# A change to a kernel

A Trainium2 kernel in raw Bass. Each change is traced through the code before it is run; then its result is given, and at the end why.

## The inputs

From the reference program:

~~~python
D_MODEL = 1024
BATCH = 1
SEQ = 512
DEPTH = 2
N_MEM = 256
EPS = 1e-6
POOL_WINDOWS = (2, 4, 8, 16)
POOL_MAX_W = max(POOL_WINDOWS)
POOL_GROUPS = len(POOL_WINDOWS)
POOL_WIDTH = D_MODEL // 2
POOL_GROUP_DIM = POOL_WIDTH // POOL_GROUPS
SGU_WIDTH = D_MODEL // 2
SGU_GROUPS = 4
SGU_GROUP_DIM = SGU_WIDTH // SGU_GROUPS
SGU_CHUNK = 128
EVEN_IN = POOL_WIDTH + 2 * SGU_WIDTH
DIL_HEADS = 8
DIL_HEAD_DIM = 64
DIL_WIDTH = DIL_HEADS * DIL_HEAD_DIM
DIL_PAIRS = ((128, 1), (512, 4), (2048, 16))
DIL_BLOCK = 128
ROPE_THETA = 500000.0
ROPE_DIM = DIL_HEAD_DIM // 4
RET_HEADS = 4
RET_HEAD_DIM = 128
RET_WIDTH = RET_HEADS * RET_HEAD_DIM
RET_CHUNK = 128
RET_THETA = 10000.0
ODD_SIZES = (DIL_WIDTH, DIL_WIDTH, DIL_WIDTH, RET_WIDTH, RET_WIDTH, RET_WIDTH, RET_WIDTH)
ODD_IN = sum(ODD_SIZES)
XATTN_HEADS = 4
XATTN_HEAD_DIM = D_MODEL // XATTN_HEADS
D_FF = -(-8 * D_MODEL // (3 * 256)) * 256
N_EVEN = (DEPTH + 1) // 2
N_ODD = DEPTH // 2
_drawn_inputs = setup_inputs
def setup_inputs(seed: int = 0) -> dict:
    key = jax.random.key(seed)
    ks = iter(jax.random.split(key, 32))
    f32 = jnp.float32
    def normal(shape, fan_in):
        return jax.random.normal(next(ks), shape, f32) * (fan_in ** -0.5)
    def gain(shape):
        return 1.0 + 0.02 * jax.random.normal(next(ks), shape, f32)
    return {
        "x": jax.random.normal(next(ks), (BATCH, SEQ, D_MODEL), f32),
        "mem": jax.random.normal(next(ks), (BATCH, N_MEM, D_MODEL), f32),
        "even_mix_norm": gain((N_EVEN, D_MODEL)),
        "even_w_in": normal((N_EVEN, D_MODEL, EVEN_IN), D_MODEL),
        "pool_w": normal((N_EVEN, POOL_GROUPS, POOL_GROUP_DIM, POOL_GROUP_DIM), POOL_GROUP_DIM),
        "pool_scale": gain((N_EVEN, POOL_WIDTH)),
        "sgu_norm": gain((N_EVEN, SGU_WIDTH)),
        "sgu_w": normal((N_EVEN, SGU_GROUPS, SGU_CHUNK, SGU_CHUNK), SGU_CHUNK),
        "sgu_b": gain((N_EVEN, SGU_GROUPS, SGU_CHUNK)),
        "even_w_out": normal((N_EVEN, POOL_WIDTH + SGU_WIDTH, D_MODEL), POOL_WIDTH + SGU_WIDTH),
        "odd_mix_norm": gain((N_ODD, D_MODEL)),
        "odd_w_in": normal((N_ODD, D_MODEL, ODD_IN), D_MODEL),
        "odd_w_out": normal((N_ODD, DIL_WIDTH + RET_WIDTH, D_MODEL), DIL_WIDTH + RET_WIDTH),
        "xattn_norm": gain((DEPTH, D_MODEL)),
        "mem_norm": gain((DEPTH, D_MODEL)),
        "xattn_wq": normal((DEPTH, D_MODEL, D_MODEL), D_MODEL),
        "xattn_wkv": normal((DEPTH, D_MODEL, 2 * D_MODEL), D_MODEL),
        "xattn_wo": normal((DEPTH, D_MODEL, D_MODEL), D_MODEL),
        "ffn_norm": gain((DEPTH, D_MODEL)),
        "ffn_w_gate_up": normal((DEPTH, D_MODEL, 2 * D_FF), D_MODEL),
        "ffn_w_down": normal((DEPTH, D_FF, D_MODEL), D_FF),
        "final_norm": gain((D_MODEL,)),
    }
def setup_inputs(seed=0):
    import zlib
    import numpy as np
    out = dict(_drawn_inputs(seed))
    spreads = {}
    factors = {'even_mix_norm': 3.057,
     'pool_scale': 4.463,
     'sgu_norm': 8.0,
     'sgu_b': 6.559,
     'odd_mix_norm': 4.555,
     'xattn_norm': 8.0,
     'mem_norm': 8.0,
     'ffn_norm': 3.24,
     'final_norm': 2.754}
    for name, (base, spread) in spreads.items():
        noise = np.random.default_rng([zlib.crc32(name.encode()), seed]).standard_normal(out[name].shape)
        drawn = base * np.exp(spread * noise) if base else spread * noise
        out[name] = __import__('jax').numpy.asarray(drawn.astype(out[name].dtype))
    for name, factor in factors.items():
        out[name] = (out[name] * factor).astype(out[name].dtype)
    return out
~~~

## The kernel

This version passes the check below. Parts that the changes do not touch are left out, as marked.

~~~python
from contextlib import ExitStack
import numpy as np
import concourse.bass as bass
from concourse import mybir
F32 = mybir.dt.float32
F32R = mybir.dt.float32r
ACT = mybir.ActivationFunctionType
ALU = mybir.AluOpType
AX = mybir.AxisListType
P = 128
D = 1024
S = 512
M = 256
KT = D // P
# ... lines 15 to 19 left out
LAYERS = 2
RING = 4
# ... lines 22 to 31 left out
PLAIN = 4
# ... lines 33 to 40 left out
FOLDS = KT // 2
# ... lines 42 to 45 left out
FOLD_SUM = {6: 1, 5: 0, 3: 2}
PLAIN_K = 16
# ... lines 48 to 62 left out
STEP_B = {1: 0, 7: 1, 6: 2, 2: 3, 4: 4, 5: 5, 3: 6}
# ... lines 64 to 76 left out
TURNED = 5
X_ORDER = (("xs", 0), ("xs", 1), ("xt", 0), ("xs", 2), ("xt", 1), ("xs", 3), ("xt", 2), ("xt", 3))
def aux_plan():
    who, at = [], {}
    def add(name, s):
        at[name] = len(who)
# ... lines 83 to 85 left out
    for layer in range(LAYERS):
# ... lines 87 to 118 left out
def program(nc, d):
    who, aux_at = aux_plan()
    with ExitStack() as ctx:
        def sem(name):
            return ctx.enter_context(nc.semaphore(name))
        def fixed(name, shape, dt=F32):
            return ctx.enter_context(nc.sbuf_tensor(name, shape, dt))
        base = (nc.sbuf_base + 31) // 32 * 32
        fixed("arena", [P, 136 * 256])
        def at(name, kib, shape, dt=F32):
            return nc.alloc_sbuf_tensor_at(name, shape, dt, offset=int(base + kib * 1024))
# ... lines 130 to 139 stand in the diff
        un = at("un", 12, [P, KT, S])
        uf_hi = at("uf_hi", 32, [P, KT, S], F32R)
        uf_lo = at("uf_lo", 48, [P, KT, S], F32R)
        s_f = [at(f"s_f{e}", 68 - 12 * e, [P, 3, S]) for e in range(2)]
# ... lines 144 to 195 left out
        hT = fixed("hT", [P, KT, S])
# ... lines 197 to 200 left out
        tmp = fixed("tmp", [P, 4, S])
        copy_1, copy_u, copy_7 = tmp[:, 2, 0:S // 2], tmp[:, 2, S // 2:S], tmp[:, 3, 0:S // 2]
# ... lines 203 to 209 left out
        sqsum = fixed("sqsum", [P, S])
        rstd_row = fixed("rstd_row", [P, S])
# ... lines 212 to 261 left out
        sq_ready = sem("sq_ready")
        sq_added = sem("sq_added")
# ... lines 264 to 304 left out
        fb_ready = sem("fb_ready")
        fbhi_ready = sem("fbhi_ready")
        fblo_ready = sem("fblo_ready")
        pre_in = sem("pre_in")
        third_in = sem("third_in")
# ... lines 310 to 315 stand in the diff
        fcopied = sem("fcopied")
        fquarter_ready = sem("fquarter_ready")
        fold_added = sem("fold_added")
        act_ready = sem("act_ready")
# ... lines 320 to 324 left out
        dve_step = sem("dve_step")
# ... lines 326 to 342 left out
        def slot_free(eng, n, i=None):
            ends, count = used[n]
            eng.wait_ge(fold_done if ends == "fold" else product_done if ends is None else acc_done if ends else unit_used,
# ... lines 346 to 418 left out
        def half(e):
            return slice(e * (S // 2), (e + 1) * (S // 2))
        def act_hi_tiles(k, n=1):
            return act_hi[:, k - PLAIN_K:k - PLAIN_K + n, :]
        def order_of(layer, i):
            return LAST_ORDER if (layer, i) == (LAYERS - 1, FOLDS - 1) else FOLD_ORDER
        def fold_at(layer, i, m):
            return 7 * (FOLDS * layer + i) + order_of(layer, i).index(m) + 1
        def fold_copy_at(layer, i, m):
            return 3 * (FOLDS * layer + i) + {1: 1, 7: 2, 6: 3}[m]
        def fold_quarter_at(layer, i, c):
            order = (11, 21, 22) if (layer, i) == (LAYERS - 1, FOLDS - 1) else (11, 22, 21)
            return 3 * (FOLDS * layer + i) + order.index(c) + 1
        def folded(layer, i):
            return 3 * (FOLDS * layer + i + 1)
        short = {F_UNIT[layer] + F_DN + j for layer in range(LAYERS) for j in range(KT)}
        def unit_cols(n):
            return slice(0, DFF - 2 * UW if n in short else UW)
        def plain_unit(layer, j):
            return F_UNIT[layer] + F_DN + j
        def fold_unit(layer, i, m=1):
            return F_UNIT[layer] + F_FOLD + 4 * i + FOLD_UNIT[m]
        def fold_number(layer, i):
            return FOLDS * layer + i
# ... lines 443 to 446 left out
        def mid_at(layer, i):
            return (FOLDS - 1) * layer + i
        def fold_bank(layer, i, m):
            e = {2: 2, 4: 1, 7: 1}.get(m, 0)
# ... lines 451 to 458 stand in the diff
            if m in (7, 5, 6):
                return fb_f[:, (7, 5, 6).index(m), :, :]
            k, c = fold_half(m)
# ... lines 462 to 475 stand in the diff
                for e in range(per):
                    mid[0] += e < per - 1
                    used.append((e == per - 1, t + j + 1 if e == per - 1 else mid[0]))
        def cols_used(t, tiles):
# ... lines 480 to 492 left out
        for layer in range(LAYERS):
# ... lines 494 to 522 left out
        def _(sp):
# ... lines 524 to 544 left out
            parts = [(out_f0[:, 0:4, :], 1, 0), (out_f0[:, 4:8, :], 2, 4), (out_f1[:, 0:2, :], 3, 8), (out_f1[:, 2:3, :], 4, 10)]
# ... lines 546 to 556 left out
        def _(act):
            def split(n, i=None):
# ... lines 559 to 565 left out
                act.activation(w_hi[:, s, c], raw[:, s, c], ACT.Copy).then_inc(hi_ready, 1)
            def residual(norm, j, gcol, t):
                act.wait_ge(acc_drained, t + 1)
                dst = sqsum[:, :] if j == 0 else tmp[:, j % 2, :]
                if j >= 3:
                    act.wait_ge(sq_added, (KT - 1) * (norm - 1) + j - 2)
                act.activation(dst, hT[:, j, :], ACT.Square).then_inc(sq_ready, 1)
                if gcol is not None:
                    dst = uf_hi if norm in (2, 5) else u_hi
# ... lines 575 to 583 left out
            def kv_hi_parts(layer, n):
                for o in kv_split_due(layer, n):
                    j = kv_tile_of(layer, o)
                    act.wait_ge(acc_drained, KV_ACC[layer] + o + 1)
                    act.activation(kv_tile(j, xk_hi, xv_hi), kv_tile(j, xk, xv), ACT.Copy).then_inc(kvhi_ready, 1)
            def y_hi_part(j, src, scale=1.0):
                act.activation(y_hi[:, j, :], src, ACT.Copy, scale=scale).then_inc(part_hi, 1)
# ... lines 591 to 594 left out
            def half_split(j, e):
                c = slice(e * (UW // 2), (e + 1) * (UW // 2))
                act.wait_ge(raw_in[j] if e else first_in[j], 16)
                act.activation(w_hi[:, j, c], raw[:, j, c], ACT.Copy).then_inc(hi_ready if e else first_hi, 1)
# ... lines 599 to 612 left out
            for j in range(KT):
# ... lines 614 to 627 left out
                if j >= 4:
                    q = j - 4
                    act.dma_start(hT[:, 2 * q:2 * q + 2, :], d["x_t"][:, 2 * q:2 * q + 2, :]).then_inc(x_in[q], 16)
# ... lines 631 to 680 left out
            def cross_attention(layer):
# ... lines 682 to 690 left out
                def turned(h):
                    for k in range(MT):
                        t = aux_at["xt", layer, h] + k
                        act.wait_ge(aux_done, t + 1)
                        act.activation(xpt_hi[:, h % 2, k, :], auxs[t % 4][:, :], ACT.Copy).then_inc(pthi_ready, 1)
                def parts(h):
# ... lines 697 to 700 left out
                def q_hi_part(j):
                    act.wait_ge(acc_drained, a0 + A_Q + j + 1)
                    act.activation(y_hi[:, j, :], xq[:, j, :], ACT.Copy).then_inc(qhi_ready, 1)
# ... lines 704 to 723 left out
            def ffn(layer):
# ... lines 725 to 733 left out
                def b_hi_part(m):
# ... lines 735 to 738 left out
                    act.activation(b_hi[:, STEP_B[m], :, :], b_raw(m), ACT.Copy).then_inc(bhi_ready, 1)
                def pair_hi(q):
# ... lines 741 to 748 left out
                    act.activation(pair_cols(w_hi, layer, q), pair_cols(raw, layer, q), ACT.Copy).then_inc(hi_ready, 2)
                def sum_hi(q):
# ... lines 751 to 754 left out
                    act.activation(s_hi[q % 2][:, b, :], s_f[q % 2][:, b, :], ACT.Copy).then_inc(shi_ready, 1)
                def copy_product(q, m):
# ... lines 757 to 759 left out
                    act.activation(pair_copy(q, m), bank_a(q)[:, :] if merged(q, m) else region_e(q) if m == 7 else region_a(q),
                                   ACT.Copy).then_inc(copied, 1)
                def low_copy(q):
# ... lines 763 to 765 left out
                    act.activation(pair_low, bank_a(q)[:, half(1)], ACT.Copy).then_inc(low_copied, 1)
                def gate_first(q):
                    act.wait_ge(quarter_ready, quarter_at(layer, q, 11))
                    act.activation(tmp[:, 0, half(0)], tmp[:, 0, half(0)], ACT.Silu).then_inc(gate_ready, 1)
# ... lines 770 to 772 left out
                def gate_second(q):
                    if q >= FIRST:
                        act.wait_ge(twelve_ready, low_at(layer, q))
                        src = tmp[:, 0, half(1)]
                    else:
                        act.wait_ge(product_done, product_at(layer, q, 3))
                        src = region_a(q)
                    act.activation(tmp[:, 0, half(1)], src, ACT.Silu).then_inc(gate_ready, 1)
                def act_hi_part(c):
# ... lines 782 to 785 left out
                    act.activation(act_hi_tiles(2 * c, 2), act_f[:, 2 * c:2 * c + 2, :], ACT.Copy).then_inc(ahi_ready, 1)
                def fold_b_hi(m):
# ... lines 788 to 792 left out
                    act.activation(fold_high(m), fold_raw(m), ACT.Copy).then_inc(fbhi_ready, 1)
                def fold_hi_part(i, m):
# ... lines 795 to 799 left out
                    act.activation(w_hi[:, n % RING, :], raw[:, n % RING, :], ACT.Copy).then_inc(hi_ready, 1)
                def fold_sum_hi(i, m):
                    if i:
                        act.wait_ge(fold_done, fold_at(layer, i - 1, m))
# ... lines 804 to 807 left out
                    elif m == 5 and i == 0:
                        act.wait_ge(pre_in, 32 * (layer + 1))
                    else:
                        act.wait_ge(lo_ready, fold_unit(layer, i, 4 if m == 3 else 7) + 1)
                    src = {6: t_mid, 5: t_pre, 3: t_last[:, :]}[m]
                    act.activation(t_hi[:, FOLD_SUM[m], :], src, ACT.Copy).then_inc(fshi_ready, 1)
# ... lines 814 to 829 stand in the diff
                        act.wait_ge(fold_done, fold_at(layer, FOLDS - 1, 5))
                    act.activation(u_hi[:, j, :], hT[:, j, :], ACT.Copy, scale=vecs[:, C_ODD + j:C_ODD + j + 1])\
                        .then_inc(uhi_ready, 1)
                for f in range(PLAIN):
# ... lines 834 to 856 left out
                for q in range(PAIRS):
# ... lines 858 to 860 left out
                    elif q % 2:
# ... lines 862 to 903 left out
                for i in range(FOLDS):
# ... lines 905 to 911 left out
                    elif layer == 0:
# ... lines 913 to 922 left out
                    elif layer == 0:
# ... lines 924 to 929 left out
                    elif layer == 0:
# ... lines 931 to 936 left out
                if layer == LAYERS - 1:
                    last_square(KT - 2, 0, 1)
                    last_square(KT - 1, 0, 2)
                    last_square(KT - 1, 1, 3)
                    last_square(KT - 2, 1, 5)
# ... lines 942 to 948 stand in the diff
                act.wait_ge(aux_free_v, freed_v(aux_at["out"] + TURNED - 1))
                act.wait_ge(rstd_ready, ROUND[6] + 2)
                for t in range(2):
                    act.activation(out_tok[:, t, :], out_tok[:, t, :], ACT.Copy, scale=rstd_tok[:, 2 + t:3 + t])\
# ... lines 953 to 955 left out
            def odd_mixer():
# ... lines 957 to 964 left out
                def partners(r, t, far):
# ... lines 966 to 968 left out
                    for q in range(0, P, far):
                        o = q + far if q // far % 2 == 0 else q - far
                        ins = act.activation(tmp[q:q + far, 2 + r % 2, :], tmp[o:o + far, r % 2, :], ACT.Copy)
                    ins.then_inc(shifted, 1)
                def dil_hi_part(r):
                    act.wait_ge(rot_ready, r + 1)
                    act.activation(dil_parts(r)[0][:, r % 4, :], turned_d[:, r % 3, :], ACT.Copy).then_inc(dhi_ready, 1)
# ... lines 976 to 982 left out
                def turned(h):
                    for e, (o, w) in enumerate(((0, 512), (512, 512), (1024, 256))):
                        t = aux_at["dt", h] + e
                        act.wait_ge(aux_done, t + 1)
                        act.activation(dpt[:, h % 2, o:o + w], auxs[t % 4][:, 0:w], ACT.Copy).then_inc(aux_free_a, 1)
# ... lines 988 to 1067 left out
        def _(pool):
# ... lines 1069 to 1073 left out
            def power(dst, src, n):
                pool.tensor_tensor(dst, src, mexp[:, 0:n], ALU.pow).then_inc(rstd_ready, 1)
# ... lines 1076 to 1078 left out
            def add_squares(norm, tiles=KT, first=1):
                for j in range(first, tiles):
                    n = (KT - 1) * (norm - 1) + j
                    pool.wait_ge(sq_ready, 8 * (norm - 1) + j + 1)
                    if j > 1:
                        pool.wait_ge(sq_added, n - 1)
                    pool.tensor_tensor(sqsum[:, :], sqsum[:, :], tmp[:, j % 2, :], ALU.add).then_inc(sq_added, 1)
            def third_sum(layer, i):
                x, y = [fold_unit(layer, i, m) for m in (1, 7)]
                pool.wait_ge(raw_in[y % RING], 16 * (y // RING + 1))
                pool.dma_start(raw[:, y % RING, :], d["weights"][x], accum_op=ALU.add).then_inc(third_in, 16)
            def first_sum(layer):
                pool.dma_start(t_pre, d["weights"][fold_unit(layer, 0, 7)]).then_inc(pre_in, 16)
                pool.wait_ge(pre_in, 32 * layer + 16)
                pool.dma_start(t_pre, d["weights"][fold_unit(layer, 0, 4)], accum_op=ALU.add).then_inc(pre_in, 16)
            def down_sums(layer):
                norm = 3 * layer + 3
                pool.wait_ge(prod_ready, PLAIN * (layer + 1))
                if layer:
                    pool.wait_ge(fslo_ready, fold_sums_at(layer - 1, FOLDS - 1, 5))
                pool.wait_ge(slo_ready, PAIRS * layer + PAIRS - 2)
# ... lines 1100 to 1109 stand in the diff
                pool.dma_start(pair_pre(q), d["weights"][pair_unit(layer, q) + 1, :, 0:512]).then_inc(first_sum_in[q % 4], 16)
            def pair_sums(layer, q):
                n = pair_unit(layer, q)
                pool.wait_ge(first_sum_in[q % 4], 32 * pre_at(layer, q) + 16)
                pool.dma_start(pair_pre(q), d["weights"][n + 1, :, 512:1024], accum_op=ALU.add)\
                    .then_inc(first_sum_in[q % 4], 16)
                pool.wait_ge(raw_in[(n + 1) % RING], 16 * ((n + 1) // RING + 1))
                pool.dma_start(raw[:, (n + 1) % RING, 512:1024], d["weights"][n, :, 0:512], accum_op=ALU.add)\
# ... lines 1118 to 1126 left out
            for g, win in enumerate(WINDOWS):
# ... lines 1128 to 1133 left out
                src, width = a_pad[:, g, :], 1
                buf = 0
                while width < win:
# ... lines 1137 to 1139 left out
                    dst = wsum[:, 2 if last else buf, :]
# ... lines 1141 to 1149 left out
                    src, buf, width = dst, 1 - buf, 2 * width
            for layer in range(LAYERS):
                if layer:
                    norm_power(3)
                    for r in range(16):
                        dst = rot_tile(r)
                        pool.wait_ge(rot_half, r + 1)
                        pool.tensor_tensor(dst, dst, tmp[:, 2 + r % 2, :], ALU.add).then_inc(rot_ready, 1)
# ... lines 1158 to 1175 left out
        def _(dve):
            chain = [0]
            def step(ins):
                chain[0] += 1
                ins.then_inc(dve_step, 1)
                return chain[0]
# ... lines 1182 to 1191 left out
            def u_lo_part(norm, j, gcol):
                hi, lo = (uf_hi, uf_lo) if norm in (2, 5) else (u_hi, u_lo)
# ... lines 1194 to 1205 left out
            def mean_to_var(norm):
# ... lines 1207 to 1209 left out
                dve.wait_ge(dve_step, n)
                dve.tensor_scalar(var_e[:, :], ssq[:, :], 1.0 / D, EPS, ALU.mult, ALU.add).then_inc(aux_free_v, 1)
            def make_row(norm):
                t = aux_at["row", norm]
                dve.wait_ge(aux_done, t + 1)
                dve.tensor_copy(rstd_row[:, :], auxs[t % 4][:, :]).then_inc(aux_free_v, 1)
                dve.wait_ge(aux_free_v, freed_v(t))
            def scaled(t, dst, sems=None, f=None):
# ... lines 1218 to 1224 left out
            def scaled_tok(t, dst, i):
                dve.wait_ge(acc_done, t + 1)
                dve.tensor_scalar(dst, acc(t)[:, :], rstd_tok[:, i:i + 1], None, ALU.mult).then_inc(acc_drained, 1)
# ... lines 1228 to 1233 left out
            def out_tile(j):
                k = aux_at["out"] + j
                if j == 0:
                    dve.wait_ge(fin_in, 16)
                    dve.wait_ge(fold_done, fold_at(1, FOLDS - 1, 7))
# ... lines 1239 to 1247 left out
            def last_scaled(e, tiles):
                k = aux_at["row", 6, e]
                dve.wait_ge(aux_done, k + 1)
                for j in tiles:
                    dst = out_f1[:, j - TURNED, :] if e else out_f0[:, j, :]
# ... lines 1253 to 1256 left out
            def residual_phase(layer, norm, a0, u0, per, gcol, with_mem=False):
                for j in range(KT):
# ... lines 1259 to 1261 left out
                    dve.tensor_tensor(hT[:, j, :], hT[:, j, :], acc(a0 + j)[:, :], ALU.add).then_inc(acc_drained, 1)
# ... lines 1263 to 1279 left out
            def kv_lo_parts(layer, n):
                for o in kv_split_due(layer, n):
                    j = kv_tile_of(layer, o)
                    dve.wait_ge(kvhi_ready, A_KV * layer + o + 1)
                    dve.tensor_tensor(kv_tile(j, xk_lo, xv_lo), kv_tile(j, xk, xv),
                                      kv_tile(j, xk_hi, xv_hi).bitcast(F32), ALU.subtract).then_inc(kvlo_ready, 1)
# ... lines 1286 to 1384 left out
            def cross_attention(layer):
# ... lines 1386 to 1428 left out
                def parts(h):
# ... lines 1430 to 1460 left out
            def ffn(layer):
# ... lines 1462 to 1486 left out
                def b_lo_part(m):
                    dve.wait_ge(bhi_ready, 7 * layer + STEP_B[m] + 1)
                    dve.tensor_tensor(b_lo[:, STEP_B[m], :, :], b_raw(m), b_hi[:, STEP_B[m], :, :].bitcast(F32),
                                      ALU.subtract).then_inc(blo_ready, 1)
                def first_sums(q):
# ... lines 1492 to 1503 left out
                    dve.wait_ge(dve_step, i)
                    return step(dve.tensor_tensor(sums[:, 1, :], sums[:, 0, :], raw[:, x, 0:512], ALU.add))
                def last_sum(q, i):
# ... lines 1507 to 1509 left out
                    dve.wait_ge(dve_step, i)
                    dve.tensor_tensor(sums[:, 2, :], sums[:, 1, :], raw[:, n % RING, 512:1024], ALU.add).then_inc(s_ready, 1)
                def pair_lo(q):
                    dve.wait_ge(hi_ready, pair_unit(layer, q) + 2)
                    dve.tensor_tensor(pair_cols(w_lo, layer, q), pair_cols(raw, layer, q),
                                      pair_cols(w_hi, layer, q).bitcast(F32), ALU.subtract).then_inc(lo_ready, 2)
                def sum_lo(q):
# ... lines 1517 to 1521 left out
                    dve.tensor_tensor(s_lo[q % 2][:, b, :], s_f[q % 2][:, b, :], s_hi[q % 2][:, b, :].bitcast(F32),
                                      ALU.subtract).then_inc(slo_ready, 1)
                def quarter(q, c):
                    f = PLAIN + 2 * (q // 2) + c // 20
                    dst = (act_f[:, f, :] if q % 2 else tmp[:, c // 20, :])[:, half(1 if c == 22 else 0)]
                    m, of = {11: (2, 1), 21: (4, 6), 22: (5, 7)}[c]
                    dve.wait_ge(product_done, product_at(layer, q, m))
                    dve.wait_ge(copied, copy_at(layer, q, of))
# ... lines 1530 to 1533 left out
                    part, copy = {11: region_c(q), 21: region_e(q), 22: region_a(q)}[c], pair_copy(q, of)
                    ins = dve.tensor_tensor(dst, part, copy[:, 0:S // 2], ALU.add)
                    if c == 22 and merged(q, 5) or c != 22 and merged(q, of):
                        low = bank_a(q)[:, half(1)] if c == 22 else copy[:, half(1)]
                        i = step(ins)
                        dve.wait_ge(dve_step, i)
                        ins = dve.tensor_tensor(dst, dst, low, ALU.add)
                    if c == 11 and merged(q, 2):
                        i = step(ins)
                        dve.wait_ge(dve_step, i)
                        ins = dve.tensor_tensor(dst, dst, bank_c(q)[:, half(1)], ALU.add)
                    ins.then_inc(quarter_ready, 1)
                def twelve(q):
                    dve.wait_ge(low_copied, low_at(layer, q))
                    dst = tmp[:, 0, half(1)] if q % 2 == 0 else act_f[:, PLAIN + q - 1, half(1)]
                    if q % 2 == 0:
                        dve.wait_ge(up_ready, third_at(layer, q - 1, 3))
                    dve.tensor_tensor(dst, region_a(q), pair_low, ALU.add).then_inc(twelve_ready, 1)
# ... lines 1552 to 1563 left out
                def up_second(q):
                    f = PLAIN + q - 1
                    dve.wait_ge(gate_ready, third_at(layer, q, 3))
                    if q >= FIRST:
                        dve.wait_ge(twelve_ready, low_at(layer, q))
                        src = act_f[:, f, half(1)]
                    else:
                        dve.wait_ge(product_done, product_at(layer, q, 3))
                        src = region_a(q)
                    dve.tensor_tensor(act_f[:, f, half(1)], src, tmp[:, 0, half(1)], ALU.mult).then_inc(up_ready, 1)
                def act_lo_part(c):
                    dve.wait_ge(ahi_ready, len(ACT_ORDER) * layer + ACT_ORDER.index(c) + 1)
                    dve.tensor_tensor(act_lo[:, 2 * c:2 * c + 2, :], act_f[:, 2 * c:2 * c + 2, :],
                                      act_hi_tiles(2 * c, 2).bitcast(F32), ALU.subtract).then_inc(act_ready, 1)
# ... lines 1578 to 1594 left out
                def fold_b_lo(m):
                    dve.wait_ge(fb_ready, 4 * layer + 4)
                    dve.wait_ge(fbhi_ready, 7 * layer + FOLD_B.index(m) + 1)
                    hi = fold_high(m).bitcast(F32)
                    dve.tensor_tensor(fold_low(m), fold_raw(m), hi, ALU.subtract).then_inc(fblo_ready, 1)
# ... lines 1600 to 1617 left out
                def fold_pre(i):
# ... lines 1619 to 1621 left out
                    dve.tensor_tensor(t_pre, t_mid, raw[:, x % RING, :], ALU.subtract).then_inc(lo_ready, 2)
                def fold_last(i):
                    if i:
                        dve.wait_ge(fold_done, fold_at(layer, i - 1, 3))
# ... lines 1626 to 1632 left out
                def fold_sum_lo(i, m):
                    dve.wait_ge(fshi_ready, fold_sums_at(layer, i, m))
                    src = {6: t_mid, 5: t_pre, 3: t_last[:, :]}[m]
                    dve.tensor_tensor(t_lo[:, FOLD_SUM[m], :], src, t_hi[:, FOLD_SUM[m], :].bitcast(F32), ALU.subtract)\
                        .then_inc(fslo_ready, 1)
                def fold_quarter(i, c):
                    norm = 3 * layer + 3
# ... lines 1640 to 1655 stand in the diff
                        j, e = 2 * i, half(1)
                        dve.wait_ge(fold_done, fold_at(layer, i, 5))
                        ins = dve.tensor_tensor(hT[:, j, e], hT[:, j, e], fold_part(layer, i, 5), ALU.add)
                    elif c == 12:
                        if (layer, i) == (LAYERS - 1, FOLDS - 1):
                            dve.wait_ge(fold_added, folded(layer, i - 1) + 4)
                        dve.wait_ge(fold_done, fold_at(layer, i, 3))
                        ins = dve.tensor_tensor(hT[:, j, e], hT[:, j, e], fold_part(layer, i, 3), ALU.add)
                    elif c == 11:
                        dve.wait_ge(fquarter_ready, fold_quarter_at(layer, i, 11))
                        dve.wait_ge(acc_drained, a0 + A_DN + KT)
                        ins = dve.tensor_tensor(hT[:, j, e], hT[:, j, e], tmp[:, 0, e], ALU.add)
                    else:
                        last = c if c != 20 else 21
                        dve.wait_ge(fquarter_ready, fold_quarter_at(layer, i, last))
                        ins = dve.tensor_tensor(hT[:, j, e], hT[:, j, e], tmp[:, 1, e], ALU.subtract)
                    ins.then_inc(fold_added, 1)
                def down_tile(j):
                    t = a0 + A_DN + j
                    dve.wait_ge(acc_done, t + 1)
                    dve.tensor_tensor(hT[:, j, :], hT[:, j, :], acc(t)[:, :], ALU.add).then_inc(acc_drained, 1)
                for f in range(PLAIN):
# ... lines 1678 to 1697 left out
                    dve.tensor_tensor(tmp[:, f % 2, :], acc(t)[:, :], rstd_row[:, :], ALU.mult).then_inc(acc_drained, 1)
# ... lines 1699 to 1711 left out
                    dve.tensor_tensor(act_f[:, f, :], acc(t + 1)[:, :], rstd_row[:, :], ALU.mult)                        .then_inc(acc_drained, 1)
# ... lines 1713 to 1865 left out
            def odd_mixer():
                a0, u0 = MIX_ACC[1], MIX_UNIT[1]
                def rotate(r):
                    dst = rot_tile(r)
# ... lines 1870 to 1876 left out
                def dil_lo_part(r):
                    dve.wait_ge(dhi_ready, r + 1)
                    hi, lo = dil_parts(r)
# ... lines 1880 to 2039 left out
        def _(pe):
# ... lines 2041 to 2091 left out
            def mean(norm):
                t = aux_at["mean", norm]
                aux_free(pe, t)
                pe.wait_ge(sq_added, (KT - 1) * norm)
# ... lines 2096 to 2244 left out
            def turn_out(j):
                k = aux_at["out"] + j
                aux_free(pe, k)
                pe.wait_ge(fold_added, folded(1, FOLDS - 2))
                for t in range(2):
                    tok = slice((2 + t) * P, (3 + t) * P)
                    ins = pe.transpose(auxs[k % 4][:, t * P:(t + 1) * P], hT[:, j, tok], ident[:, :])
                ins.then_inc(aux_done, 1)
            def last_sum(e, squares, first=False, last=False):
                k = aux_at["mean", 6, e]
                for i in range(2):
                    tok = slice((2 * e + i) * P, (2 * e + i + 1) * P)
                    ins = pe.matmul(auxs[k % 4][:, i:i + 1], squares[:, tok], mean_w[:, :], start=first and i == 0,
                                    stop=last and i == 1)
                return ins
            def last_row(e):
                k = aux_at["row", 6, e]
                aux_free(pe, k)
                pe.wait_ge(rstd_ready, ROUND[6] + 1 + e)
                for i in range(2):
                    ins = pe.transpose(auxs[k % 4][:, i * P:(i + 1) * P],
                                       rstd_tok[:, 2 * e + i:2 * e + i + 1].broadcast_to([P, P]), ident[:, :])
# ... lines 2267 to 2273 stand in the diff
                last_sum(0, tmp[:, 1, :], last=True).then_inc(aux_done, 1)
            def second_half_sum():
                pe.wait_ge(sq_ready, 8 * 5 + KT + 2)
                last_sum(1, tmp[:, 0, :], last=True).then_inc(aux_done, 1)
                last_row(1)
            def ffn(layer):
                norm = 3 * layer + 2
                u0, a0 = F_UNIT[layer], F_ACC[layer]
                def product(q, m):
                    half_unit, sums = {1: 0, 2: 1, 4: 2, 7: 3}, {5: 0, 6: 1, 3: 2}
                    if m in half_unit:
                        n, c = pair_unit(layer, q) + half_unit[m] // 2, half_unit[m] % 2 * 512
                        hi, lo = [w[:, n % RING, c:c + 512] for w in (w_hi, w_lo)]
                    else:
                        hi, lo = [w[q % 2][:, sums[m], :] for w in (s_hi, s_lo)]
# ... lines 2289 to 2309 left out
                    for k in range(4):
                        w = slice(k * P, (k + 1) * P)
                        x_h, x_l = b_hi[:, STEP_B[m], k, :], b_lo[:, STEP_B[m], k, :]
                        first = k == 0 and m in (1, 2, 7)
                        if merged(q, m):
                            pe.matmul((bank_c(q) if m == 2 else bank_a(q))[:, :], hi[:, w], b_both[:, :, STEP_B[m], k, :], start=first, stop=False,
                                      skip_group_check=True)
# ... lines 2317 to 2332 left out
                def fold(i, m, at_k=None):
                    if m in FOLD_UNIT:
                        n = fold_unit(layer, i, m)
                        pe.wait_ge(fold_lo, fold_lo_at(layer, i, m))
                        hi, lo = [w[:, n % RING, :] for w in (w_hi, w_lo)]
                    else:
                        pe.wait_ge(fslo_ready, fold_sums_at(layer, i, m))
                        hi, lo = [w[:, FOLD_SUM[m], :] for w in (t_hi, t_lo)]
                    out = fold_part(layer, i, m)
                    if i == 0:
                        pe.wait_ge(fblo_ready, 7 * layer + FOLD_ORDER.index(m) + 1)
                    if m in (1, 7, 2) and i < 2 and (i + layer) % 2 == 0:
                        pe.wait_ge(acc_drained, a0 + A_DN + {1: 5, 7: 6, 2: 7}[m])
                    if m == 1:
                        if i >= 2:
                            pe.wait_ge(fold_added, folded(layer, i - 2))
                        elif (i + layer) % 2:
                            pe.wait_ge(quarter_ready, quarters_at(layer, PAIRS - 1))
                    if m == 6:
                        pe.wait_ge(fcopied, fold_copy_at(layer, i, 1))
                    if m == 4:
                        pe.wait_ge(fcopied, fold_copy_at(layer, i, 7))
                    if m == 5:
                        pe.wait_ge(fcopied, fold_copy_at(layer, i, 6))
                    alone = (layer, i) == (LAYERS - 1, FOLDS - 1)
                    if m == 3 and alone:
                        pe.wait_ge(acc_drained, a0 + A_DN + KT)
                    elif m == 3:
                        pe.wait_ge(fquarter_ready, fold_quarter_at(layer, i, 22))
# ... lines 2362 to 2370 stand in the diff
                    ins.then_inc(fold_done, 1)
                def down_part(j, k0, k1):
                    t, n = a0 + A_DN + j, plain_unit(layer, j)
                    s = n % RING
                    if k0 == PLAIN_K:
# ... lines 2376 to 2381 left out
                    for k in range(k0, k1):
                        if j == 0:
                            pe.wait_ge(act_ready, len(ACT_ORDER) * layer + ACT_ORDER.index(k // 2) + 1)
                        w = slice((k - PLAIN_K) * P, (k - PLAIN_K + 1) * P)
                        ins = three(accs[t % 4][:, :], w_hi[:, s, w], w_lo[:, s, w], act_hi_tiles(k)[:, 0, :],
                                    act_lo[:, k, :], k == PLAIN_K, k == FT - 1)
                    if k1 == FT:
                        ins.then_inc(acc_done, 1)
                for j in range(2):
                    down_part(j, PLAIN_K, FT - 2)
                for j in range(2):
                    down_part(j, FT - 2, FT)
                for j in range(2, KT):
                    down_part(j, PLAIN_K, FT)
                for i in range(FOLDS):
                    if (layer, i) == (LAYERS - 1, FOLDS - 1):
# ... lines 2398 to 2400 left out
                if layer == LAYERS - 1:
# ... lines 2402 to 2411 left out
                    def in_last(k):
                        if k == 4:
                            last_row(0)
                        if k == 6:
                            aux_free(pe, aux_at["mean", 6, 1])
                            last_sum(1, sqsum, first=True)
                            pe.wait_ge(sq_ready, 8 * 5 + KT + 1)
# ... lines 2419 to 2596 left out
def weight_units(w):
# ... lines 2598 to 2609 left out
    def put_kv(layer):
        parts = (rows(w["xattn_wkv"][layer][:, 0:D]), cols(w["xattn_wkv"][layer][:, D:]))
        for part in parts if layer else parts[::-1]:
            put(part)
    for layer in range(LAYERS):
# ... lines 2615 to 2643 left out
def kernel(**inputs):
# ... lines 2645 to 2669 left out
    parts, half, turned = r.results[0]["out_h"], S // 2, TURNED * P
# ... lines 2671 to 2677 left out
~~~

## The check

Each version is built for the chip and then run in the instruction-level simulator with its race detector on. The run must end, and the outputs must be finite and agree with the reference within bounds. A version can fail by a data race, a semaphore race, a deadlock, NaN or inf, wrong values, a read of memory that it has not written, or a refusal by the build. The simulator fills memory that was never written with NaN and refuses most reads of bytes that still belong to an earlier tile. The race detector takes semaphore waits and drains, with what follows from them, as order. Queue order serves between TensorE's matmuls and transposes, except in the row-tile case below; on another engine it does not order a compute instruction's write after an earlier compute instruction's read, whatever the distance. It also counts as data races, when nothing orders them, two engines on one PSUM bank and 32-partition quadrant, reads included; two matmuls from different row tiles of one tiling mode into one bank and quadrant; and two Pool instructions in which different Q7 cores both read or both write the same 16 partitions, the cores being counted from each operand's start partition. A wait on an engine's compute instruction covers its earlier compute instructions. Most reads of SBUF or PSUM bytes last written under another tensor's name are refused, padding included.

## Change 1, to the kernel above

~~~diff
--- before.py
+++ after.py
@@ -130,10 +130,9 @@
         act_f = at("act_f", 0, [P, FT, S])
         act_lo = at("act_lo", 0, [P, FT, S], F32R)
         act_hi = at("act_hi", 44, [P, FT - PLAIN_K, S], F32R)
-        fold_hi = at("fold_hi", 56, [P, PLAIN_K, S], F32R)
+        fold_both = at("fold_both", 0, [P, 2, 28, S], F32R)
+        fb_both = at("fb_both", 88, [P, 2, 3, KT, S // 2], F32R)
         fb_f = at("fb_f", 88, [P, 3, KT, S // 2])
-        fb_lo = at("fb_lo", 88, [P, 3, KT, S // 2], F32R)
-        fb_hi = at("fb_hi", 112, [P, 3, KT, S // 2], F32R)
         t_lo = at("t_lo", 32, [P, 3, UW], F32R)
         t_last = at("t_last", 40, [P, UW])
         t_hi = at("t_hi", 44, [P, 3, UW], F32R)
@@ -310,6 +309,7 @@
         mem_again = sem("mem_again")
         fold_lo = sem("fold_lo")
         mid_ready = sem("mid_ready")
+        square_in = sem("square_in")
         fshi_ready = sem("fshi_ready")
         fslo_ready = sem("fslo_ready")
         fold_done = sem("fold_done")
@@ -451,8 +451,20 @@
             if m == 3 and (layer, i) == (LAYERS - 1, FOLDS - 1):
                 e = 3
             return auxs[e] if (i + layer) % 2 else accs[(F_ACC[layer] + A_DN + e) % 4]
-        def fold_part(layer, i, m):
-            return fold_bank(layer, i, m)[:, 0:S // 2]
+        def fold_part(layer, i, m, e=0):
+            return fold_bank(layer, i, m)[:, half(e)]
+        def fold_wide(layer, i):
+            return 0 < i < FOLDS - layer
+        def fold_sum_copy(layer, i, m):
+            if fold_wide(layer, i):
+                return {1: tmp[:, 2, :], 6: tmp[:, 3, :], 7: rstd_row[:, :]}[m]
+            return {1: copy_1, 6: copy_u, 7: copy_7}[m]
+        def fold_moving(m, k):
+            if m in (7, 5, 6):
+                return fb_both[:, :, (7, 5, 6).index(m), k, :]
+            return fold_both[:, :, k + (0 if m in (1, 4) else KT), half(1 if m in (3, 4) else 0)]
+        def squares_in(layer, j):
+            return 16 * (5 * layer + j)
         def fold_half(m):
             return slice(0 if m in (1, 4) else KT, KT if m in (1, 4) else 2 * KT), half(1 if m in (3, 4) else 0)
         def fold_raw(m):
@@ -462,14 +474,14 @@
             return act_f[:, k, c]
         def fold_high(m):
             if m in (7, 5, 6):
-                return fb_hi[:, (7, 5, 6).index(m), :, :]
+                return fb_both[:, 1, (7, 5, 6).index(m), :, :]
             k, c = fold_half(m)
-            return fold_hi[:, k, c]
+            return fold_both[:, 1, k, c]
         def fold_low(m):
             if m in (7, 5, 6):
-                return fb_lo[:, (7, 5, 6).index(m), :, :]
+                return fb_both[:, 0, (7, 5, 6).index(m), :, :]
             k, c = fold_half(m)
-            return act_lo[:, k, c]
+            return fold_both[:, 0, k, c]
         used, mid = [], [0]
         def rows_used(t, tiles, per=1):
             for j in range(tiles):
@@ -814,16 +826,16 @@
                 def fold_copy(i, m):
                     act.wait_ge(fold_done, fold_at(layer, i, m))
                     if i:
-                        act.wait_ge(fquarter_ready, fold_quarter_at(layer, i - 1, {1: 11, 6: 21, 7: 22}[m]))
+                        act.wait_ge(fquarter_ready, fold_quarter_at(layer, i - 1, 21))
                     else:
                         act.wait_ge(quarter_ready, quarters_at(layer, PAIRS - 1))
-                    dst = {1: copy_1, 6: copy_u, 7: copy_7}[m]
-                    act.activation(dst, fold_part(layer, i, m), ACT.Copy).then_inc(fcopied, 1)
+                    src = fold_bank(layer, i, m)[:, :] if fold_wide(layer, i) else fold_part(layer, i, m)
+                    act.activation(fold_sum_copy(layer, i, m), src, ACT.Copy).then_inc(fcopied, 1)
                 def down_square(j):
                     norm = 3 * layer + 3
                     act.wait_ge(fold_added, folded(layer, j // 2))
                     if j >= 3:
-                        act.wait_ge(sq_added, (KT - 1) * (norm - 1) + j - 2)
+                        act.wait_ge(square_in, squares_in(layer, j - 2))
                     act.activation(sqsum[:, :] if j == 0 else tmp[:, j % 2, :], hT[:, j, :], ACT.Square).then_inc(sq_ready, 1)
                 def next_hi(j):
                     if j == 0:
@@ -942,7 +954,7 @@
                     last_scale()
             def last_square(j, e, added):
                 act.wait_ge(fold_added, folded(LAYERS - 1, FOLDS - 2) + added)
-                act.wait_ge(sq_added, (KT - 1) * 5 + KT - 3)
+                act.wait_ge(square_in, squares_in(1, 5))
                 act.activation(tmp[:, j % 2, half(e)], hT[:, j, half(e)], ACT.Square).then_inc(sq_ready, 1)
             turned_rows = d["out"][:, 11 * (S // 2):].rearrange("p (t f) -> p t f", t=2)
             def last_scale():
@@ -1100,10 +1112,23 @@
                 first_sum(layer)
                 third_sum(layer, 0)
                 third_sum(layer, 1)
-                for i in range(2, FOLDS):
-                    third_sum(layer, i)
-                    add_squares(norm, 2 * i - 2, max(1, 2 * i - 4))
-                add_squares(norm, KT if layer == 0 else KT - 2, KT - 4)
+                third_sum(layer, 2)
+                square_sums(layer, 1, 2)
+                third_sum(layer, 3)
+                square_sums(layer, 2, 6)
+                if layer == 0:
+                    for j in (KT - 2, KT - 1):
+                        pool.wait_ge(sq_ready, 8 * (norm - 1) + j + 1)
+                        if j == KT - 2:
+                            pool.wait_ge(square_in, squares_in(0, 5))
+                        pool.tensor_tensor(sqsum[:, :], sqsum[:, :], tmp[:, j % 2, :], ALU.add)\
+                            .then_inc(sq_added, KT - 2 if j == KT - 2 else 1)
+            def square_sums(layer, j0, j1):
+                for j in range(j0, j1):
+                    if j > 1:
+                        pool.wait_ge(square_in, squares_in(layer, j - 1))
+                    pool.wait_ge(sq_ready, 8 * (3 * layer + 2) + j + 1)
+                    pool.dma_start(sqsum[:, :], tmp[:, j % 2, :], accum_op=ALU.add).then_inc(square_in, 16)
             def pair_plain(layer, q):
                 if q >= FIRST + 4:
                     pool.wait_ge(slo_ready, PAIRS * layer + q - 3)
@@ -1640,16 +1665,39 @@
                     m, of = {11: (2, 1), 21: (4, 6), 22: (5, 7)}[c]
                     if c == 11:
                         if i:
-                            dve.wait_ge(sq_added, (KT - 1) * (norm - 1) + 2 * i - 1)
+                            dve.wait_ge(square_in, squares_in(layer, 2 * i - 1))
                             dve.wait_ge(fold_added, folded(layer, i - 1))
                         else:
                             dve.wait_ge(up_ready, third_at(layer, PAIRS - 1, 3))
                     dve.wait_ge(fold_done, fold_at(layer, i, m))
                     dve.wait_ge(fcopied, fold_copy_at(layer, i, of))
-                    copy = {11: copy_1, 21: copy_u, 22: copy_7}[c]
-                    dve.tensor_tensor(tmp[:, c // 20, half(1 if c == 22 else 0)], fold_part(layer, i, m), copy, ALU.add)\
+                    wide = fold_wide(layer, i)
+                    if wide and c == 21:
+                        dve.wait_ge(fold_added, folded(layer, i - 1) + 1)
+                    dst = tmp[:, 1 if c == 22 else 0, :] if wide else tmp[:, c // 20, half(1 if c == 22 else 0)]
+                    src = fold_bank(layer, i, m)[:, :] if wide else fold_part(layer, i, m)
+                    dve.tensor_tensor(dst, src, fold_sum_copy(layer, i, of), ALU.add)\
                         .then_inc(fquarter_ready, 1)
+                def fold_add_wide(i, c):
+                    j = 2 * i + (c == 20)
+                    e = {11: half(0), 20: slice(0, S), 12: half(1)}[c]
+                    out, op = hT[:, j, e], ALU.subtract if c == 20 else ALU.add
+                    if c == 11:
+                        dve.wait_ge(fquarter_ready, fold_quarter_at(layer, i, 11))
+                        parts = [tmp[:, 0, half(h)] for h in range(2)]
+                    elif c == 20:
+                        dve.wait_ge(fquarter_ready, fold_quarter_at(layer, i, 21))
+                        out = out.rearrange("p (a t) -> p a t", a=2)
+                        parts = [tmp[:, 0:2, half(h)] for h in range(2)]
+                    else:
+                        dve.wait_ge(fold_done, fold_at(layer, i, 3))
+                        parts = [fold_part(layer, i, 3, h) for h in range(2)]
+                    k = step(dve.tensor_tensor(out, out, parts[0], op))
+                    dve.wait_ge(dve_step, k)
+                    dve.tensor_tensor(out, out, parts[1], op).then_inc(fold_added, 1)
                 def fold_add(i, c):
+                    if fold_wide(layer, i):
+                        return fold_add_wide(i, c)
                     j = 2 * i + c // 20
                     e = slice(0, S) if c == 20 else half(c % 10 - 1)
                     if c == 32:
@@ -2267,7 +2315,7 @@
                 ins.then_inc(aux_done, 1)
             def first_half_sum():
                 aux_free(pe, aux_at["mean", 6, 0])
-                pe.wait_ge(sq_added, (KT - 1) * 5 + KT - 3)
+                pe.wait_ge(square_in, squares_in(1, 5))
                 last_sum(0, sqsum, first=True)
                 pe.wait_ge(sq_ready, 8 * 5 + KT)
                 last_sum(0, tmp[:, 0, :])
@@ -2362,9 +2410,14 @@
                     for k in range(KT):
                         w = slice(k * P, (k + 1) * P)
                         x_h, x_l = fold_high(m)[:, k, :], fold_low(m)[:, k, :]
-                        pe.matmul(out, hi[:, w], x_h, start=(k == 0 and (m in (1, 2, 7) or m == 3 and alone)), stop=False,
-                                  skip_group_check=True)
-                        pe.matmul(out, hi[:, w], x_l, start=False, stop=False, skip_group_check=True)
+                        first = k == 0 and (m in (1, 2, 7) or m == 3 and alone)
+                        if fold_wide(layer, i):
+                            pe.matmul(fold_bank(layer, i, m)[:, :], hi[:, w], fold_moving(m, k), start=first, stop=False,
+                                      skip_group_check=True)
+                            out = fold_part(layer, i, m, 1)
+                        else:
+                            pe.matmul(out, hi[:, w], x_h, start=first, stop=False, skip_group_check=True)
+                            pe.matmul(out, hi[:, w], x_l, start=False, stop=False, skip_group_check=True)
                         ins = pe.matmul(out, lo[:, w], x_h, start=False, stop=(k == KT - 1), skip_group_check=True)
                         if at_k is not None:
                             at_k(k)
~~~

### Trace

1. The hunks in order.
- Tensors: `fold_hi`, `fb_lo` and `fb_hi` become `fold_both` at 0 KiB and `fb_both` at 88 KiB, axis 1 being low then high.
- Semaphore `square_in` is new.
- Helpers: `fold_part` takes a half. `fold_wide`, `fold_sum_copy` (with `tmp[:, 2]`, `tmp[:, 3]`, `rstd_row`), `fold_moving` and `squares_in` are new.
- `fold_high` and `fold_low` point at the new tensors.
- ACT `fold_copy` waits for quarter 21 of the previous fold and copies a whole bank when wide. `down_square` and `last_square` wait on `square_in`.
- Pool: squares 1 to 5 are added by accumulating DMA. In layer 0, squares 6 and 7 are added by `tensor_tensor`.
- DVE: wide quarters and `fold_add_wide`.
- PE: `first_half_sum` waits on `square_in`; wide folds issue a 512-column matmul.

2. Addresses. FT is 2816/128 = 22. `fold_both` is 2 x 28 x 2 KiB = 112 KiB, so its high part begins at 56 KiB, where `fold_hi` began. `fb_both` is 2 x 24 KiB from 88, so low is at 88 and high at 112, as before. The top stays at 136 KiB. The high write and low write go through `fold_high` and `fold_low`, and the moving reads use the same two names, so no printed read changes name against its writer.

3. Are the moving operand and PSUM output legal? `fold_both[:, :, k, half]` is [128, 2, 256], 512 columns, one 2 KiB bank of fp32. The output's first half gets hi-weight times low x and its second half gets hi times high. Then lo-weight times high x is added to the second half through `fold_part(layer, i, m, 1)`. The product is half 0 plus half 1. With `start` at k = 0 for m in 1, 7, 2, the whole bank's bits are cleared and all 512 columns written; m = 6, 5, 3 and 4 then accumulate on both halves. The narrow three terms are reproduced.

4. Which folds are wide? FOLDS = 4: layer 0 has i = 1, 2, 3, and layer 1 has i = 1, 2. The `alone` fold (1, 3) stays narrow, so its separate bank for m = 3 is untouched.

5. Do the sums come out right? Quarter 11 puts bank 2 plus `tmp[:, 2]` in `tmp[:, 0]`; `fold_add_wide` adds both halves to the first half of hT tile 2i. Quarter 22 goes to `tmp[:, 1]` and 21 to `tmp[:, 0]`. Case 20 views hT tile 2i+1 as [P, 2, 256] and subtracts `tmp[:, 0:2, half(h)]` for both h, so a = 0 takes quarter 21 and a = 1 takes 22. Case 12 adds both halves of product 3. Each case increments `fold_added` once, keeping three per fold, and `dve_step` separates the two chained operations. Each DVE instruction has at most one PSUM input.

6. Can quarter 21 overwrite `tmp[:, 0]` while add 11 reads it? `dve.wait_ge(fold_added, folded(layer, i - 1) + 1)` stands before it and is met by add 11, the first add. The DVE call sequence is left out, so that add 11 precedes quarter 21 is not visible; `fold_quarter_at` with order 11, 22, 21 agrees with it.

7. Scratch copies. `rstd_row` is overwritten by ACT from i = 1 on. ACT first waits for quarter 21 of fold i-1, a DVE instruction later than the printed rate-scaling reads, and that wait covers earlier DVE instructions. For fold (1, 3), copies return to `copy_1`, `copy_u` and `copy_7`; the wait on 21, third in order, covers all three wide readers. Could the stronger wait for copy 1 hang? Quarter 21 of i-1 needs products of fold i-1, which are earlier in the PE queue than fold i's first, and quarter (i, 11) already waits for `folded(layer, i - 1)`. No cycle appears.

8. Counts of `square_in`. Layer 0 gives j = 1 to 5, 80 in all, and layer 1 the same, 160. `squares_in(1, 5)` is 160. Quarter (i, 11) waits for 2i-1 squares: 1, 3, 5, the same tiles as the former `sq_added` wait. `down_square(3)` needs square 1 consumed (16), and `down_square(7)` needs square 5 (80). Each DMA from j = 2 waits for the previous one, as accumulating DMAs on the same bytes require. The order of `third_sum` calls relative to squares 1 and 2 to 3 is unchanged.

9. Counts of `sq_added`. Layer 0 adds KT - 2 = 6 at j = 6 and 1 at j = 7, a total of 7, so `mean` waiting for (KT - 1) * norm = 21 is satisfied after both. Norm 6 no longer uses it in the printed lines.

10. The Pool pair in layer 0, run by hand with norm = 3:
- j = 6: `pool.wait_ge(sq_ready, 23)`, `pool.wait_ge(square_in, 80)`, then `tensor_tensor(sqsum, sqsum, tmp[:, 0, :])` with `sq_added` += 6.
- j = 7: `pool.wait_ge(sq_ready, 24)`, then `tensor_tensor(sqsum, sqsum, tmp[:, 1, :])` with `sq_added` += 1.

What orders the second after the first? The `square_in` wait sits under `if j == KT - 2:` and there is no other branch. The removed path, `add_squares`, carried `if j > 1: pool.wait_ge(sq_added, n - 1)` for exactly this chain, and that wait is not here.

11. Might `sq_ready` at 24 imply it? It comes from ACT `down_square(7)`, which waits on `fold_added` at `folded(0, 3)` and `square_in` at 80. The first is DVE adds and the second is DMA 5; both can be complete before Pool's j = 6 add finishes. The ACT lines between squares 6 and 7 are left out, but nothing printed there waits for `sq_added`. So the second Pool instruction reads and rewrites `sqsum` with no semaphore between it and the first, which reads and writes the same bytes.

12. Does Pool queue order help? By the Trainium skill's GPSIMD reference, completion does not hold back the next Pool instruction, and core k starts it when its own share is done. Both operands start at partition 0, so each core meets its own partitions and silicon values may well be right. The check, however, takes waits and drains as order, and on Pool the queue does not order a write after an earlier read. The j = 7 write to `sqsum` follows the j = 6 read without either.

13. Weighing. Layout, products, sums and counts close. The one open place is the pair of in-place Pool adds in layer 0, squares 6 and 7, unordered on every schedule. The values would probably agree, so the forecast is a data race on `sqsum`.

Verdict before the run: it fails with a data race (chance of passing: 12 in 100).

### Result

The version failed with a data race.

~~~text
RaceCondition: Single-core race (core 0)
READ(sqsum) without proper synchronization with prior op WRITE(sqsum) which is Pool instruction #93, but this READ is only synchronized with Pool instructions through #39.
Prior Instruction I-2779 :  PL TensorTensor out=[dt.float32@sqsum_set:[[512, 128], [1, 512]]] in=[dt.float32@sqsum_set:[[512, 128], [1, 512]], dt.float32@tmp_set:[[2048, 128], [1, 512]]] op=AluOpType.add  update:S[sq_added]+=6
Current Instruction I-2781 :  PL TensorTensor wait:S[sq_ready]>=24 out=[dt.float32@sqsum_set:[[512, 128], [1, 512]]] in=[dt.float32@sqsum_set:[[512, 128], [1, 512]], dt.float32@tmp_set+512:[[2048, 128], [1, 512]]] op=AluOpType.add  update:S[sq_added]++1
~~~

## Trying a fix

Steps 10 and 11 found it: Pool #93, I-2779, adds square 6 with `sq_added` += 6, and I-2781 reads `sqsum` after only `sq_ready` >= 24, covering Pool through #39. The second add must wait for `sq_added` at 14 + 6 = 20; `square_sums` already chains its DMAs.

~~~diff
--- before.py
+++ after.py
@@ -1122,4 +1122,6 @@
                         if j == KT - 2:
                             pool.wait_ge(square_in, squares_in(0, 5))
+                        else:
+                            pool.wait_ge(sq_added, (KT - 1) * norm - 1)
                         pool.tensor_tensor(sqsum[:, :], sqsum[:, :], tmp[:, j % 2, :], ALU.add)\
                             .then_inc(sq_added, KT - 2 if j == KT - 2 else 1)
~~~

With norm = 3 the new wait is 20, which only the completed square-6 add reaches, so both the read and the write of `sqsum` follow it. The last add still raises the count to 21 for `mean`. Pool waits on an earlier instruction of its own, so no cycle arises. The remaining risk is a second fault behind this one, in the wide folds, the DMA chain or layer 1; the printed waits there appear to close. Chance of passing: 87 in 100.

The patched version passed the check.

The run confirms that a wait for `sq_added` at 20 orders the square-7 add after the square-6 add and that no further fault shows in this check; the patched version was not run on a chip. The patch cures the fault with a completion wait between two adds that are dependent anyway. It gives up only overlap between those two adds and no part of the change.

## Why change 1 failed

The check takes waits and drains, with what follows from them, as order. The message shows that the Pool queue alone did not order the read of `sqsum` after the earlier Pool write. Before the change, `add_squares` protected the pair with `if j > 1: pool.wait_ge(sq_added, n - 1)`.

The Trainium skill's GPSIMD reference gives the stale read for partitions that a different core wrote. Here each core meets its own partitions. Whether a core's own pushed write has landed before its next read is not settled by that, so harm on a chip is unclear.

The trace in hindsight. The forecast was right, and steps 10 and 11 decided it. Step 12 names the write after the j = 6 read; the message reports the read after the write, which step 11 also has. Recounted and found to hold: 112 KiB, 56, 88 and 112 KiB, 80, 160, 6 + 1, 21. Step 2 is loose in one phrase: the wide moving reads go through `fold_moving`, not through `fold_high` and `fold_low`, but they name the same tensors, `fold_both` and `fb_both`. Step 6 rested on the left-out DVE call order and step 11 on left-out ACT lines. The patched version keeps the layout, the wide products, the `square_in` counts and the DVE call order, so its pass settles step 6's doubt for this check. The message settles step 11's: no left-out ACT wait orders the second add after the first.

To carry over. When a helper that chains in-place Pool adds is replaced by inline code, trace each remaining pair on the accumulator and require a wait on the previous add's own increment, a drain, or another wait that can be met only after that add has completed. A wait for the next operand's readiness does not supply it unless that readiness itself depends on the previous add.
